# A change to a kernel

A Trainium2 kernel in Tile. Each change is traced through the code before it is run; then its result is given, and at the end why.

## The inputs

From the reference program:

~~~python
D_MODEL = 2048
BATCH = 1
SEQ = 256
DEPTH = 1
CHUNK = 64
Q_BLOCK = 128
N_MIXERS = 3
RMS_EPS = 1e-6
SB_HEADS = 16
SB_HEAD_DIM = D_MODEL // SB_HEADS
HG_HEADS = 16
HG_KEY_DIM = D_MODEL // HG_HEADS
HG_VAL_DIM = D_MODEL // HG_HEADS
HG_WIDTH = HG_HEADS * HG_KEY_DIM
MLA_HEADS = 16
MLA_NOPE = 128
MLA_ROPE = 64
MLA_V = 128
MLA_Q_RANK = 768
MLA_KV_RANK = 512
ROPE_THETA = 10000.0
D_FF = 4 * D_MODEL
LEFT_CHUNKS = 8
BAND = LEFT_CHUNKS + 1
MIX_WIDTH = D_MODEL
ATTN_WIDTH = MIX_WIDTH // 2
POOL_WIDTH = MIX_WIDTH - ATTN_WIDTH
HEAD_DIM = 128
N_HEADS = ATTN_WIDTH // HEAD_DIM
REL_CLIP = 128
POOL_WINDOWS = (2, 4, 8, 16)
N_POOL_GROUPS = len(POOL_WINDOWS)
POOL_GROUP = POOL_WIDTH // N_POOL_GROUPS
IN_WIDTH = 3 * ATTN_WIDTH + POOL_WIDTH
D_FF_2 = 5632
CONV_WIDTH = 3
NORM_EPS = 1e-6
_drawn_inputs = setup_inputs
def setup_inputs(seed=0):
    out = dict(first_inputs(seed))
    for name, value in second_inputs(seed + 1).items():
        if name != "x":
            out[name + "_2"] = value
    return out
def setup_inputs(seed=0):
    import zlib
    import numpy as np
    out = dict(_drawn_inputs(seed))
    spreads = {}
    factors = {'norm_mix': 3.372,
     'norm_mlp': 2.848,
     'pre_mix_g_2': 3.315,
     'rel_bias_2': 4.647,
     'pool_scale_2': 3.78,
     'post_mix_g_2': 3.456,
     'pre_ffn_g_2': 3.311,
     'conv_b_2': 6.974,
     'post_ffn_g_2': 4.804}
    for name, (base, spread) in spreads.items():
        noise = np.random.default_rng([zlib.crc32(name.encode()), seed]).standard_normal(out[name].shape)
        drawn = base * np.exp(spread * noise) if base else spread * noise
        out[name] = __import__('jax').numpy.asarray(drawn.astype(out[name].dtype))
    for name, factor in factors.items():
        out[name] = (out[name] * factor).astype(out[name].dtype)
    return out
~~~

## The kernel

This version passes the check below.

~~~python
from contextlib import ExitStack
import concourse.bass as bass
import concourse.tile as tile
from concourse import mybir
from concourse._compat import with_exitstack
from concourse.masks import make_identity
F32 = mybir.dt.float32
F32R = mybir.dt.float32r
AF = mybir.ActivationFunctionType
ALU = mybir.AluOpType
AX = mybir.AxisListType
P = 128
T = 256
D = 2048
KD = D // P
NC = D // 512
HEADS1 = 16
HEADS2 = 8
NQ = 4
F2 = 5632
FC = 4
FT = F2 // P // FC
FTILES = 2 * FC * FT
EPS = 1e-6
RING = 50
GROUP = 8
BLK = 128
CHUNK = 64
HALVES = (slice(0, 256), slice(256, 512))
class Unit:
    def __init__(self, src, blocks, width, mm, evac):
        self.src = src
        self.blocks = blocks
        self.width = width
        self.mm = mm
        self.evac = evac
        self.acc = None
        self.halves = []
    def w(self, j):
        for a, b, hi, lo in self.halves:
            if a <= j < b:
                s = slice((j - a) * self.width, (j - a + 1) * self.width)
                return hi[:, s], lo[:, s]
        raise IndexError(j)
@with_exitstack
def tile_two_blocks(ctx: ExitStack, tc: tile.TileContext, xT, x_tok, w_q_k, w_v, w_o, w1, w2,
                    w_q_k2, w_u2, w_v2, w_pool, w_o2, w_up, w_down,
                    g_mix, vecs, g_fin, g_post, g_post2, rel, out):
    nc = tc.nc
    V, A, G, PE = nc.vector, nc.scalar, nc.gpsimd, nc.tensor
    const = ctx.enter_context(tc.tile_pool(name="const", bufs=1))
    wp = ctx.enter_context(tc.tile_pool(name="wp", bufs=3))
    ring = ctx.enter_context(tc.tile_pool(name="ring", bufs=RING))
    tmp = ctx.enter_context(tc.tile_pool(name="tmp", bufs=1))
    psa = ctx.enter_context(tc.tile_pool(name="psa", bufs=4, space=bass.MemoryType.PSUM))
    psx = ctx.enter_context(tc.tile_pool(name="psx", bufs=4, space=bass.MemoryType.PSUM))
    def slot(dt, name):
        return ring.tile([P, 512], dt, tag="slot", name=name)
    def t256(name):
        return tmp.tile([P, T], F32, tag="t256", name=name, bufs=10)
    def t384(name):
        return tmp.tile([P, 384], F32, tag="t384", name=name, bufs=6)
    def small(name):
        return tmp.tile([P, 8], F32, tag="small", name=name, bufs=10)
    def rbt(name):
        return tmp.tile([P, T], F32, tag="rb", name=name, bufs=2)
    def aux(name):
        return psx.tile([P, 512], F32, tag="aux", name=name)
    def accum(name):
        return psa.tile([P, 512], F32, tag="acc", name=name)
    units = []
    tasks = {}
    queue = {}
    late = {}
    hurried = set()
    clock = [0]
    st = {}
    def at(step, place, fn):
        tasks.setdefault((step, place), []).append(fn)
    def run(step, place):
        for fn in tasks.pop((step, place), []):
            fn()
    def later(n, fn):
        if st.get("now"):
            fn()
        else:
            queue.setdefault(clock[0] + n, []).append(fn)
    def hold(first, n, step=None, place="A"):
        for k in range(first, first + n):
            late[k] = (first + n if step is None else step, place)
    def hi_copy(dst, src, scale=1.0):
        A.activation(out=dst[:, 0:T], in_=src, func=AF.Copy, scale=scale)
    def lo_copy(dst, src):
        V.tensor_tensor(out=dst[:, T:2 * T], in0=src, in1=dst[:, 0:T].bitcast(F32), op=ALU.subtract)
    def lo_scaled(dst, src, g):
        V.scalar_tensor_tensor(out=dst[:, T:2 * T], in0=src, scalar=g,
                               in1=dst[:, 0:T].bitcast(F32), op0=ALU.mult, op1=ALU.subtract)
    def load(i):
        u = units[i]
        n = u.blocks * u.width
        u.raw = wp.tile([P, 2048], F32, tag="raw", name=f"raw{i}", bufs=3)
        nc.sync.dma_start(out=u.raw[:, 0:n], in_=u.src)
    def halves(i):
        u = units[i]
        b0 = (u.blocks + 1) // 2
        for a, b in ((0, b0), (b0, u.blocks)):
            hi = wp.tile([P, 1024], F32R, tag="hi", name=f"hi{i}_", bufs=6)
            lo = wp.tile([P, 1024], F32R, tag="lo", name=f"lo{i}_", bufs=6)
            u.halves.append((a, b, hi, lo))
            yield a * u.width, b * u.width, hi, lo
    def split(i, eng=V):
        raw = units[i].raw
        for a, b, hi, lo in halves(i):
            hi, lo = hi[:, 0:b - a], lo[:, 0:b - a]
            A.activation(out=hi, in_=raw[:, a:b], func=AF.Copy)
            yield lambda a=a, b=b, hi=hi, lo=lo: eng.tensor_tensor(
                out=lo, in0=raw[:, a:b], in1=hi.bitcast(F32), op=ALU.subtract)
    def block(u, j, op, first, last):
        hi, lo = u.w(j)
        if last:
            PE.matmul(u.acc[:, 0:T], lhsT=lo, rhs=op[:, 0:T], start=False, stop=False)
            PE.matmul(u.acc, lhsT=hi, rhs=op, start=False, stop=True)
        else:
            PE.matmul(u.acc, lhsT=hi, rhs=op, start=first, stop=False)
            PE.matmul(u.acc[:, 0:T], lhsT=lo, rhs=op[:, 0:T], start=False, stop=False)
    def features(u, ops, order=None, part=None):
        order = range(u.blocks) if order is None else order
        a, b = part or (0, len(order))
        n = len(order)
        if a == 0:
            u.acc = accum("acc")
        def lead(k):
            PE.matmul(u.acc, lhsT=u.w(order[k])[0], rhs=ops[order[k]], start=k == 0, stop=k == n - 1)
        def rest(k):
            PE.matmul(u.acc[:, 0:T], lhsT=u.w(order[k])[1], rhs=ops[order[k]][:, 0:T], start=False, stop=False)
        for g in range(a, b, GROUP):
            some = range(g, min(g + GROUP, b))
            for f in ((rest, lead) if b == n and some[-1] == n - 1 and g else (lead, rest)):
                for k in some:
                    f(k)
    def pair(i, ops, order, tail, mid=None, end=None):
        u, v = units[i], units[i + 1]
        n = len(order)
        features(u, ops, order, (0, n - tail))
        if mid:
            mid()
        features(v, ops, order, (0, n - tail))
        features(u, ops, order, (n - tail, n))
        features(v, ops, order, (n - tail, n))
        if end:
            end()
    def keep_warm(n):
        ps = aux("ps_warm")
        for _ in range(n):
            PE.matmul(ps[:, 0:P], lhsT=ones, rhs=ones, start=True, stop=True)
    def nothing(u):
        pass
    def tokens(some, accs, first, last, one_by_one):
        wide = [slice(0, 512)]
        todo = [(n, k, t, c) for n, (u, _) in enumerate(some) for k in range(u.blocks)
                for t in range(2) for c in (HALVES if len(accs) > 2 and t else wide)]
        if one_by_one:
            todo.sort(key=lambda x: (x[2], x[3].start))
        for n, k, t, c in todo:
            u, ops = some[n]
            hi, lo = u.w(k)
            xh = ops[k][:, t * P:(t + 1) * P]
            xl = ops[k][:, T + t * P:T + (t + 1) * P]
            acc = accs[2][:, c] if c.start else accs[t][:, c]
            PE.matmul(acc, lhsT=xh, rhs=hi[:, c], start=first and n == k == 0, stop=False)
            PE.matmul(acc, lhsT=xh, rhs=lo[:, c], start=False, stop=False)
            PE.matmul(acc, lhsT=xl, rhs=hi[:, c], start=False,
                      stop=last and n == len(some) - 1 and k == u.blocks - 1)
    def token_units(srcs, ops, evac, apart=0):
        accs = []
        at_k = 0
        i0, n = len(units), len(srcs)
        def mine(j, at_k):
            u = units[i0 + j]
            return u, [ops[at_k + k] for k in range(u.blocks)]
        for j, (src, nk) in enumerate(srcs):
            def mm(u, j=j, at_k=at_k):
                if j == 0:
                    accs.extend(accum("acc") for _ in range(3 if apart else 2))
                if j < n - apart:
                    tokens([mine(j, at_k)], accs, j == 0, j == n - 1, False)
                elif j == n - apart:
                    ks = [at_k + sum(x[1] for x in srcs[j:m]) for m in range(j, n)]
                    tokens([mine(j + m, k) for m, k in enumerate(ks)], accs, j == 0, True, True)
            def ev(u, j=j):
                if j == n - 1:
                    evac(accs)
            units.append(Unit(src, nk, 512, mm, ev))
            at_k += nk
    def whole(u):
        t = t256("half")
        A.activation(out=t, in_=u.acc[:, T:2 * T], func=AF.Copy)
        return t
    def squares(src, col):
        junk = slot(F32, "junk")[:, 0:src.shape[-1]]
        A.activation(out=junk, in_=src, func=AF.Square, accum_out=col)
    def root(src, dst):
        A.activation(out=dst, in_=src, func=AF.Ln, scale=1.0 / D, bias=eps)
        A.activation(out=dst, in_=dst, func=AF.Exp, scale=-0.5)
    def diag(col):
        dg = t256("diag")
        for t in range(2):
            V.tensor_scalar(out=dg[:, t * P:(t + 1) * P], in0=ident, scalar1=col[:, t:t + 1],
                            scalar2=None, op0=ALU.mult)
        return dg
    def spread(name):
        st[name] = rbt(name)
        ps = aux("ps_rb")
        PE.matmul(ps[:, 0:T], lhsT=ones, rhs=st[name + "_d"], start=True, stop=True)
        A.activation(out=st[name], in_=ps[:, 0:T], func=AF.Copy)
    def column_root(cols, dst):
        v = small("v")
        V.tensor_reduce(out=v[:, 0:1], in_=cols, axis=AX.X, op=ALU.add)
        root(v[:, 0:1], dst)
    def factor_of(c, rb, col):
        for t in range(2):
            column_root(c[:, 4 * t:4 * t + 4], c[:, 8 + t:9 + t])
        st[col] = c[:, 8:10]
        st[rb + "_d"] = diag(st[col])
    def columns(name):
        st[name] = const.tile([P, 16], F32, name=name)
        return st[name]
    resT = {}
    turned = {}
    def turn(n):
        for b in range(2):
            ps = aux("ps_turn")
            for t in range(2):
                for c in range(2):
                    f = 2 * b + c
                    PE.transpose(ps[:, c * T + t * P:c * T + (t + 1) * P],
                                 resT[n, t][:, f * P:(f + 1) * P], ident)
            turned[n, b] = ps
    def operands(ops, n, gain, order=(0, 1, 2, 3)):
        for f in order:
            m = 4 * n + f
            ops[m] = slot(F32R, "a")
            src, g = turned[n, f // 2][:, (f % 2) * T:(f % 2 + 1) * T], gains[gain][:, m:m + 1]
            hi_copy(ops[m], src, g)
            lo_scaled(ops[m], src, g)
    xin = []
    res = []
    def res_of(m):
        return res[m // 2][:, (m % 2) * T:(m % 2 + 1) * T]
    qk = {}
    zz = {}
    A1 = {}
    o1 = {}
    V1 = {}
    def evac_scaled(store, h, part, r):
        def f(u):
            if part == 0:
                store[h] = slot(F32, "qk")
            t = whole(u)
            def by_factor():
                V.tensor_tensor(out=store[h][:, part * T:(part + 1) * T], in0=t, in1=st[r], op=ALU.mult)
            def g():
                V.tensor_tensor(out=t, in0=u.acc[:, 0:T], in1=t, op=ALU.add)
                if r in st:
                    by_factor()
                else:
                    unscaled.append(by_factor)
            later(1, g)
        return f
    unscaled = []
    def scale_some(n):
        for fn in unscaled[0:n]:
            fn()
        del unscaled[0:n]
    def mm_start(u):
        for k, v in enumerate(units[0:4]):
            v.acc = accum("acc") if k < 2 else aux("acc")
        for n in range(4):
            for v in units[0:4]:
                some = range(4 * n, 4 * n + 4)
                for k in some:
                    PE.matmul(v.acc, lhsT=v.w(k)[0], rhs=xin[k], start=k == 0, stop=False)
                for k in some:
                    PE.matmul(v.acc[:, 0:T], lhsT=v.w(k)[1], rhs=xin[k][:, 0:T], start=False, stop=k == KD - 1)
    def mm_spread(rb, ops):
        def f(u):
            features(u, ops, None, (0, KD // 2))
            spread(rb)
            features(u, ops, None, (KD // 2, KD))
        return f
    SPREAD1 = 7
    for h in range(HEADS1):
        for part in range(2):
            i = len(units)
            mm = (mm_start if i == 0 else nothing if i < 4 else
                  mm_spread("rb1", xin) if i == SPREAD1 else (lambda u: features(u, xin)))
            units.append(Unit(w_q_k[h, part], KD, BLK, mm, evac_scaled(qk, h, part, "rb1")))
    for k in range(4):
        hold(k, 1, 4 + k // 3, "ABC"[k % 3])
    for t in range(2):
        at(2 + t, "B", lambda t=t: load_tokens(t))
        for n in range(NC):
            at(5 + t, ("ABCC", "BBCC")[t][n], lambda n=n, t=t: squares(resT[n, t], st["c1"][:, 4 * t + n:4 * t + n + 1]))
    at(4, "B", lambda: load_vectors())
    at(9, "C", lambda: prepare())
    at(SPREAD1, "A", lambda: factor_of(st["c1"], "rb1", "col1"))
    for k in range(4):
        at(SPREAD1 + 1 + k // 3, "ABC"[k % 3], lambda: scale_some(2))
    def sb_scores(h):
        ps = aux("ps_z")
        q, k = qk[h][:, 0:T], qk[h][:, T:2 * T]
        PE.matmul(ps[:, 0:T], lhsT=k[:, 0:P], rhs=q, start=True, stop=True)
        PE.matmul(ps[:, T:T + P], lhsT=k[:, P:T], rhs=q[:, P:T], start=True, stop=True)
        zz[h] = ps
    def later_only(ap, fill):
        d = ap[:, 0:384].rearrange("p (b q) -> p b q", b=3)[:, 0:3:2, :]
        G.affine_select(out=d, in_=d, pattern=[[0, 2], [1, P]], compare_op=ALU.is_gt,
                        fill=fill, base=0, channel_multiplier=-1)
    scale = float(P) ** -0.5
    def sb_chain(h):
        z, e = t384("z"), t384("e")
        V.tensor_scalar(out=z, in0=zz[h][:, 0:384], scalar1=scale, scalar2=None, op0=ALU.mult)
        V.scalar_tensor_tensor(out=e, in0=z, scalar=-1.0, in1=z, op0=ALU.mult, op1=ALU.min)
        zz[h] = (z, e)
        def a():
            A.activation(out=e, in_=e, func=AF.Exp)
            A.activation(out=e, in_=e, func=AF.Ln, bias=1.0)
            later(1, b)
        def b():
            V.scalar_tensor_tensor(out=e, in0=z, scalar=0.0, in1=e, op0=ALU.max, op1=ALU.add)
            later_only(e, 0.0)
            later(1, c)
        def c():
            hi, lo = slot(F32R, "sp_hi"), slot(F32R, "sp_lo")
            A.activation(out=hi[:, 0:384], in_=e, func=AF.Copy)
            zz[h] = (z, e, hi, lo)
            later(1, d)
        def d():
            _, _, hi, lo = zz[h]
            V.tensor_tensor(out=lo[:, 0:384], in0=e, in1=hi[:, 0:384].bitcast(F32), op=ALU.subtract)
        later(1, a)
    def sb_sums(h):
        z, sp, hi, lo = zz[h]
        ps = aux("ps_s")
        PE.matmul(ps[:, 0:384], lhsT=tri, rhs=hi[:, 0:384], start=True, stop=False)
        PE.matmul(ps[:, 0:384], lhsT=tri, rhs=lo[:, 0:384], start=False, stop=False)
        PE.matmul(ps[:, P:T], lhsT=ones, rhs=sp[:, T:384], start=False, stop=True)
        zz[h] = (z, ps)
    def sb_chain_c(h):
        z, ps = zz.pop(h)
        a = slot(F32, "A1")
        V.tensor_tensor(out=z, in0=z, in1=ps[:, 0:384], op=ALU.subtract)
        later_only(z, -1e30)
        A1[h] = a
        later(1, lambda: A.activation(out=a[:, 0:384], in_=z, func=AF.Exp))
    for h in range(HEADS1):
        s = max(2 * h, SPREAD1 - 1 + 3 * h // 2)
        at(s + 2, "E", lambda h=h: sb_scores(h))
        at(s + 3, "A", lambda h=h: sb_chain(h))
        at(s + 4, "E", lambda h=h: sb_sums(h))
        at(s + 5, "A", lambda h=h: sb_chain_c(h))
    def evac_values(vt, c, col):
        def f(accs):
            vt[c] = []
            for t in range(2):
                v = slot(F32, "V")
                A.activation(out=v, in_=accs[t], func=AF.Copy, scale=st[col][:, t:t + 1])
                vt[c].append(v)
        return f
    def attend(h, probs, vt, o):
        c, d = h // 4, (h % 4) * P
        ps = aux("ps_o")
        PE.matmul(ps[:, 0:T], lhsT=vt[c][0][:, d:d + P], rhs=probs[h][:, 0:T], start=True, stop=False)
        PE.matmul(ps[:, P:T], lhsT=vt[c][1][:, d:d + P], rhs=probs[h][:, T:384], start=False, stop=True)
        o[h] = ps
    def attend_out(h, o):
        t, ps = slot(F32R, "o"), o[h]
        hi_copy(t, ps[:, 0:T])
        later(1, lambda: lo_copy(t, ps[:, 0:T]))
        o[h] = t
    BV1 = len(units)
    for c in range(4):
        token_units([(w_v[c, j], 4) for j in range(4)], xin, evac_values(V1, c, "col1"))
    for c in range(3):
        for j in range(4):
            s = BV1 + 4 * c + 4 + j
            at(s, "E", lambda h=4 * c + j: attend(h, A1, V1, o1))
            at(s + 1, "A", lambda h=4 * c + j: attend_out(h, o1))
    a2 = {}
    a4 = {}
    def evac_residual(n, then=None):
        def f(accs):
            for t in range(2):
                V.tensor_tensor(out=resT[n, t], in0=accs[t], in1=resT[n, t], op=ALU.add)
            if then:
                later(1, lambda: then(n))
        return f
    def squares2(n):
        for t in range(2):
            squares(resT[n, t], st["c2"][:, 4 * t + n:4 * t + n + 1])
    BO1 = len(units)
    at(BO1, "A", lambda: columns("c2"))
    for j in range(4):
        at(BO1 + j // 2, "E", lambda h=12 + j: attend(h, A1, V1, o1))
        at(BO1 + j // 2 + 1, "A", lambda h=12 + j: attend_out(h, o1))
    for n in range(NC):
        token_units([(w_o[n, j], 4) for j in range(4)], o1, evac_residual(n, squares2))
        if n < NC - 1:
            at(len(units), "E", lambda n=n: turn(n))
            at(len(units) + 1, "A", lambda n=n: operands(a2, n, "mlp"))
    def last_turn(ops, gain, then):
        def f():
            turn(NC - 1)
            operands(ops, NC - 1, gain)
            then()
        return f
    hid = {}
    def evac_hidden(f):
        def g(u):
            t, w = whole(u), t256("sq_relu")
            def h():
                V.tensor_tensor(out=t, in0=u.acc[:, 0:T], in1=t, op=ALU.add)
                V.scalar_tensor_tensor(out=t, in0=t, scalar=0.0, in1=st["rb2"], op0=ALU.max, op1=ALU.mult)
                later(1, square)
            def square():
                A.activation(out=w, in_=t, func=AF.Square)
                hid[f] = slot(F32R, "hid")
                hi_copy(hid[f], w)
                later(1, lambda: lo_copy(hid[f], w))
            later(1, h)
        return g
    def pairs(first, ops, n, tail, mid=None, end=None):
        def f(m):
            if m == 0:
                return lambda u: pair(first, ops, list(range(n)), tail, mid, end)
            if m == 1:
                return nothing
            return lambda u: features(u, ops)
        hold(first, 2)
        hurried.add(first - 1)
        return f
    def last_sums(n):
        for t in range(2):
            r, w, i = resT[n, t], slot(F32, "w"), 4 * t + n
            st["normed", n, t] = w
            squares(r, st["c3"][:, i:i + 1])
            V.tensor_tensor(out=w, in0=r, in1=bc[n], op=ALU.mult)
            squares(w, st["c4"][:, i:i + 1])
    bc = []
    def broadcast(src):
        bc.clear()
        for n in range(NC):
            t = slot(F32, "gain")
            nc.gpsimd.dma_start(out=t, in_=src[:, n * 512:(n + 1) * 512])
            bc.append(t)
    for q in range(NQ):
        last = q == NQ - 1
        if q == 0:
            mm = pairs(len(units), a2, KD, 4, last_turn(a2, "mlp", lambda: factor_of(st["c2"], "rb2", "col2")),
                       lambda: spread("rb2"))
        else:
            mm = lambda f: (lambda u: features(u, a2))
        for f in range(KD):
            units.append(Unit(w1[q, f], KD, BLK, mm(f), evac_hidden(f)))
        if last:
            at(len(units), "A", lambda: (broadcast(g_fin), columns("c3"), columns("c4")))
        for n in range(NC):
            token_units([(w2[q, n, j], 4) for j in range(4)], hid, evac_residual(n, last_sums if last else None))
            if last and n < NC - 1:
                at(len(units), "E", lambda n=n: turn(n))
                at(len(units) + 1, "A", lambda n=n: operands(a4, n, "both"))
    B2 = len(units)
    def factor34():
        c, s, w = small("col34"), small("s4"), small("w4")
        for t in range(2):
            column_root(st["c3"][:, 4 * t:4 * t + 4], c[:, t:t + 1])
            V.tensor_reduce(out=s[:, t:t + 1], in_=st["c4"][:, 4 * t:4 * t + 4], axis=AX.X, op=ALU.add)
        st["col3"], st["col34"] = c, c[:, 4:6]
        V.tensor_tensor(out=c[:, 2:4], in0=c[:, 0:2], in1=c[:, 0:2], op=ALU.mult)
        V.tensor_tensor(out=w[:, 0:2], in0=s[:, 0:2], in1=c[:, 2:4], op=ALU.mult)
        root(w[:, 0:2], w[:, 2:4])
        V.tensor_tensor(out=c[:, 4:6], in0=c[:, 0:2], in1=w[:, 2:4], op=ALU.mult)
        st["rb34_d"] = diag(c[:, 4:6])
    def normed(n):
        for t in range(2):
            resT[n, t] = st.pop(("normed", n, t))
            A.activation(out=resT[n, t], in_=resT[n, t], func=AF.Copy, scale=st["col3"][:, t:t + 1])
    for n in range(NC):
        at(B2 + 4 + 2 * n, "B", lambda n=n: normed(n))
    qk2 = {}
    ss = {}
    P2 = {}
    o2 = {}
    V2 = {}
    mm = pairs(len(units), a4, KD, 4, last_turn(a4, "both", factor34), lambda: spread("rb34"))
    for h in range(HEADS2):
        for part in range(2):
            units.append(Unit(w_q_k2[h, part], KD, BLK, mm(2 * h + part), evac_scaled(qk2, h, part, "rb34")))
    def ca_scores(h):
        ps = aux("ps_s2")
        q, k = qk2[h][:, 0:T], qk2[h][:, T:2 * T]
        PE.matmul(ps[:, 0:P], lhsT=q[:, 0:P], rhs=k[:, 0:P], start=True, stop=True)
        PE.matmul(ps[:, P:384], lhsT=q[:, P:T], rhs=k, start=True, stop=True)
        b = tmp.tile([P, 384], F32, tag="bias", name="bias", bufs=2)
        nc.sync.dma_start(out=b, in_=rel[h])
        G.memset(b[0:CHUNK, CHUNK:P], -1e30)
        G.memset(b[0:CHUNK, P + 3 * CHUNK:384], -1e30)
        ss[h] = (ps, b)
    tiles = ((0, P), (P, 384))
    def ca_chain(h):
        ps, b = ss[h]
        s, c = t384("s"), small("mx")
        ss[h] = s
        V.scalar_tensor_tensor(out=s, in0=ps[:, 0:384], scalar=scale, in1=b, op0=ALU.mult, op1=ALU.add)
        for n, (x0, x1) in enumerate(tiles):
            V.tensor_reduce(out=c[:, n:n + 1], in_=s[:, x0:x1], axis=AX.X, op=ALU.max, negate=True)
        def e():
            for n, (x0, x1) in enumerate(tiles):
                A.activation(out=s[:, x0:x1], in_=s[:, x0:x1], func=AF.Exp, bias=c[:, n:n + 1],
                             accum_out=c[:, 2 + n:3 + n])
            later(1, f)
        def f():
            V.reciprocal(out=c[:, 4:6], in_=c[:, 2:4])
            for n, (x0, x1) in enumerate(tiles):
                V.tensor_scalar(out=s[:, x0:x1], in0=s[:, x0:x1], scalar1=c[:, 4 + n:5 + n],
                                scalar2=None, op0=ALU.mult)
        later(1, e)
    def ca_turn(h):
        s = ss[h]
        ps = aux("ps_pt")
        for n in range(3):
            PE.transpose(ps[:, n * P:(n + 1) * P], s[:, n * P:(n + 1) * P], ident)
        ss[h] = ps
    def ca_keep(h):
        p = slot(F32, "P2")
        A.activation(out=p[:, 0:384], in_=ss.pop(h)[:, 0:384], func=AF.Copy)
        P2[h] = p
    for h in range(HEADS2):
        s = B2 + max(2 * h, 1)
        at(s + 2, "E", lambda h=h: ca_scores(h))
        at(s + 3, "A", lambda h=h: ca_chain(h))
        at(s + 4, "E", lambda h=h: ca_turn(h))
        at(s + 5, "A", lambda h=h: ca_keep(h))
    BU = len(units)
    pooled = {}
    def counts():
        st["inv"] = []
        for n in range(2):
            iv = slot(F32, "inv")
            for k in range(2):
                w = 2 << (2 * n + k)
                V.memset(iv[:, k * T:(k + 1) * T], 1.0 / w)
                V.tensor_scalar(out=pos[:, 16:32], in0=pos[:, 0:16], scalar1=float(w), scalar2=None, op0=ALU.min)
                V.reciprocal(out=iv[:, k * T:k * T + 16], in_=pos[:, 16:32])
            st["inv"].append(iv)
    at(BU, "C", counts)
    def padded(name):
        return tmp.tile([P, 16 + T], F32, tag="pad", name=name, bufs=3)
    def evac_u(m):
        def f(u):
            g = m // 2
            t, x = whole(u), padded("u")
            G.memset(x[:, 0:16], 0.0)
            def sums():
                V.tensor_tensor(out=t, in0=u.acc[:, 0:T], in1=t, op=ALU.add)
                V.tensor_tensor(out=x[:, 16:16 + T], in0=t, in1=st["rb34"], op=ALU.mult)
                y = padded("y")
                G.tensor_tensor(out=y[:, 2:272], in0=x[:, 2:272], in1=x[:, 1:271], op=ALU.add)
                for k in range(1, g + 1):
                    w, sh = padded("w"), 1 << k
                    G.tensor_tensor(out=w[:, 2 * sh:272], in0=y[:, 2 * sh:272], in1=y[:, sh:272 - sh], op=ALU.add)
                    y = w
                mean = t256("mean")
                G.tensor_tensor(out=mean, in0=y[:, 16:272],
                                in1=st["inv"][g // 2][:, (g % 2) * T:(g % 2 + 1) * T], op=ALU.mult)
                G.tensor_tensor(out=mean, in0=mean, in1=x[:, 16:272], op=ALU.subtract)
                pooled[m] = slot(F32R, "pooled")
                def keep():
                    hi_copy(pooled[m], mean)
                    later(1, lambda: lo_copy(pooled[m], mean))
                later(3, keep)
            later(1, sums)
        return f
    for m in range(8):
        units.append(Unit(w_u2[m], KD, BLK, lambda u: features(u, a4), evac_u(m)))
    BV2 = len(units)
    token_units([(w_v2[0, j], 4) for j in range(4)], a4, evac_values(V2, 0, "col34"))
    def mm_pool(u):
        for g in range(4):
            ps = aux("ps_pool")
            for dt in range(2):
                half = ps[:, dt * T:(dt + 1) * T]
                for kt in range(2):
                    hi, lo = u.w(g * 4 + kt * 2 + dt)
                    op = pooled[2 * g + kt]
                    PE.matmul(half, lhsT=hi, rhs=op[:, 0:T], start=kt == 0, stop=False)
                    PE.matmul(half, lhsT=hi, rhs=op[:, T:2 * T], start=False, stop=False)
                    PE.matmul(half, lhsT=lo, rhs=op[:, 0:T], start=False, stop=kt == 1)
            for dt in range(2):
                m = 2 * g + dt
                half, by = ps[:, dt * T:(dt + 1) * T], gains["pool"][:, m:m + 1]
                o2[8 + m] = slot(F32R, "p")
                hi_copy(o2[8 + m], half, by)
                lo_scaled(o2[8 + m], half, by)
    units.append(Unit(w_pool, 16, BLK, mm_pool, nothing))
    token_units([(w_v2[1, j], 4) for j in range(4)], a4, evac_values(V2, 1, "col34"))
    BO2 = len(units)
    for h in range(8):
        s = BV2 + 4 + h if h < 4 else BO2
        at(s, "E", lambda h=h: attend(h, P2, V2, o2))
        at(s + 1, "A", lambda h=h: attend_out(h, o2))
    class Ordered:
        def __getitem__(self, k):
            return o2[(k + 8) % 16]
    mg = {}
    def evac_o2(n):
        def f(accs):
            if n == 0:
                st["c5"] = const.tile([P, 16], F32, name="c5")
            c = st["c5"]
            for t in range(2):
                mg[n, t] = slot(F32, "m")
                parts = [accs[1][:, HALVES[0]], accs[-1][:, HALVES[1]]]
                if n < NC - 1 or t == 0:
                    squares(accs[t], c[:, 4 * t + n:4 * t + n + 1])
                else:
                    for x, part in enumerate(parts):
                        squares(part, c[:, 7 + x:8 + x])
                if n == NC - 1:
                    column_root(c[:, 4 * t:4 + 5 * t], c[:, 9 + t:10 + t])
                if n == NC - 1 and t == 1:
                    join(2, 0)
                if n < NC - 1 or t == 0:
                    V.tensor_tensor(out=mg[n, t], in0=accs[t], in1=bc[n], op=ALU.mult)
                if n == NC - 1 and t == 0:
                    join(0, 0)
                    join(1, 0)
            st["last_m"] = parts
        return f
    def join(n, t):
        r = resT[n, t]
        V.scalar_tensor_tensor(out=r, in0=mg[n, t], scalar=st["c5"][:, 9 + t:10 + t], in1=r,
                               op0=ALU.mult, op1=ALU.add)
    at(BO2, "A", lambda: broadcast(g_post))
    for n in range(NC):
        token_units([(w_o2[n, j], 4) for j in range(4)], Ordered(), evac_o2(n), 1 if n == NC - 1 else 0)
    BF = len(units)
    a6 = {}
    def mm_first(u):
        three = units[BF:BF + 3]
        parts = split(BF + 2, G)
        c6 = columns("c6")
        def operands6(n):
            operands(a6, n, "ffn", (0, 2, 1, 3))
        def products(n, some):
            for k in (0, 2, 1, 3):
                for v in some:
                    block(v, 4 * n + k, a6[4 * n + k], n == k == 0, n == k == 3)
        for v in three:
            v.acc = accum("acc")
        two, third = three[0:2], three[2:3]
        keep_warm(9)
        join(0, 1)
        turn(0)
        join(1, 1)
        operands6(0)
        turn(1)
        next(parts)()
        products(0, two)
        join(2, 1)
        operands6(1)
        turn(2)
        next(parts)()
        products(1, two)
        for part, half in zip(st["last_m"], HALVES):
            V.tensor_tensor(out=mg[NC - 1, 1][:, half], in0=part, in1=bc[NC - 1][:, half], op=ALU.mult)
        join(3, 0)
        join(3, 1)
        products(0, third)
        operands6(2)
        turn(3)
        products(2, two)
        products(1, third)
        operands6(3)
        products(3, two[0:1])
        products(3, two[1:2])
        products(2, third)
        products(3, third)
        def squares6(n):
            for t in range(2):
                squares(resT[n, t], c6[:, 4 * t + n:4 * t + n + 1])
        for n in range(NC):
            at(BF + 1, "ABCC"[n], lambda n=n: squares6(n))
        at(BF + 2, "A", lambda: factor_of(c6, "rb6", "col6"))
    ff = {}
    gate = {}
    K_TANH = 0.7978845608028654
    def conv(u, n, then):
        t, c = whole(u), t256("c")
        def f():
            V.tensor_tensor(out=t, in0=u.acc[:, 0:T], in1=t, op=ALU.add)
            V.tensor_tensor(out=t, in0=t, in1=st["rb6"], op=ALU.mult)
            later(1, g)
        def g():
            A.activation(out=c, in_=t, func=AF.Identity, bias=cw[:, 4 * n + 3:4 * n + 4],
                         scale=cw[:, 4 * n + 2:4 * n + 3])
            later(1, h)
        def h():
            V.scalar_tensor_tensor(out=c[:, 1:T], in0=t[:, 0:T - 1], scalar=cw[:, 4 * n + 1:4 * n + 2],
                                   in1=c[:, 1:T], op0=ALU.mult, op1=ALU.add)
            V.scalar_tensor_tensor(out=c[:, 2:T], in0=t[:, 0:T - 2], scalar=cw[:, 4 * n:4 * n + 1],
                                   in1=c[:, 2:T], op0=ALU.mult, op1=ALU.add)
            later(1, lambda: then(c))
        later(1, f)
    def evac_gate(n, f):
        def then(c):
            s = t256("s")
            A.activation(out=s, in_=c, func=AF.Square)
            def a():
                V.tensor_scalar(out=s, in0=s, scalar1=0.044715 * K_TANH, scalar2=K_TANH, op0=ALU.mult, op1=ALU.add)
                G.tensor_tensor(out=s, in0=s, in1=c, op=ALU.mult)
                later(1, b)
            def b():
                A.activation(out=s, in_=s, func=AF.Tanh)
                later(1, d)
            def d():
                gate[f] = t256("gate")
                V.scalar_tensor_tensor(out=gate[f], in0=s, scalar=1.0, in1=c, op0=ALU.add, op1=ALU.mult)
            later(1, a)
        return lambda u: conv(u, n, then)
    def evac_up(n, f):
        def then(c):
            G.tensor_tensor(out=c, in0=gate.pop(f), in1=c, op=ALU.mult)
            def keep():
                ff[f] = slot(F32R, "ff")
                hi_copy(ff[f], c)
                later(1, lambda: lo_copy(ff[f], c))
            later(1, keep)
        return lambda u: conv(u, n, then)
    ya = {}
    def evac_down(fc, n):
        def f(accs):
            last = fc == FC - 1
            if last and n == 0:
                st["c7"] = const.tile([P, 16], F32, name="c7")
            if last and n == NC - 1:
                return end(accs)
            for t in range(2):
                if fc == 0:
                    ya[n, t] = slot(F32, "y")
                    A.activation(out=ya[n, t], in_=accs[t], func=AF.Copy)
                    continue
                y = ya[n, t]
                V.tensor_tensor(out=y, in0=accs[t], in1=y, op=ALU.add)
                if last:
                    c = st["c7"]
                    later(1, lambda y=y, t=t: squares(y, c[:, 4 * t + n:4 * t + n + 1]))
                    later(2, lambda y=y: V.tensor_tensor(out=y, in0=y, in1=bc[n], op=ALU.mult))
        return f
    def end(accs):
        c = st["c7"]
        n = NC - 1
        sq = [[c[:, 3:4]], [c[:, 7:8], c[:, 8:9]]]
        factor, known, dg = [c[:, 9:10], c[:, 10:11]], c[:, 11:14], t256("diag")[:, 0:P]
        def more(x, src, dst):
            V.tensor_scalar(out=dst, in0=src, scalar1=1.0 / D, scalar2=known[:, x:x + 1], op0=ALU.mult, op1=ALU.add)
        def raise_to(t, src, x):
            A.activation(out=factor[t], in_=src, func=AF.Ln, scale=1.0 / D, bias=known[:, x:x + 1])
            A.activation(out=factor[t], in_=factor[t], func=AF.Exp, scale=-0.5)
        def add(t, part, acc, col):
            y = ya[n, t][:, part]
            V.tensor_tensor(out=y, in0=acc[:, part], in1=y, op=ALU.add)
            squares(y, col)
        def result(m, t):
            y = ya[m, t]
            V.scalar_tensor_tensor(out=y, in0=y, scalar=factor[t], in1=resT[m, t], op0=ALU.mult, op1=ALU.add)
            store(nc.sync, y, m, t)
        def store(queue, y, m, t):
            queue.dma_start(out=out[t * P:(t + 1) * P, m * 512:(m + 1) * 512], in_=y)
        def gained(t):
            V.tensor_tensor(out=ya[n, t], in0=ya[n, t], in1=bc[n], op=ALU.mult)
        for t in range(2):
            V.tensor_reduce(out=known[:, t:t + 1], in_=c[:, 4 * t:4 * t + 3], axis=AX.X, op=ALU.add)
        V.tensor_scalar(out=known[:, 0:2], in0=known[:, 0:2], scalar1=1.0 / D, scalar2=EPS, op0=ALU.mult, op1=ALU.add)
        add(0, slice(0, 512), accs[0], sq[0][0])
        raise_to(0, sq[0][0], 0)
        gained(0)
        add(1, HALVES[0], accs[1], sq[1][0])
        for m in (1, 2, 3):
            result(m, 0)
        more(1, sq[1][0], known[:, 2:3])
        ps = aux("ps_end")
        PE.matmul(ps, lhsT=ident, rhs=resT[0, 1], start=True, stop=False)
        add(1, HALVES[1], accs[2], sq[1][1])
        result(0, 0)
        raise_to(1, sq[1][1], 2)
        gained(1)
        keep_warm(7)
        V.tensor_scalar(out=dg, in0=ident, scalar1=factor[1], scalar2=None, op0=ALU.mult)
        PE.matmul(ps, lhsT=dg, rhs=ya[0, 1], start=False, stop=True)
        y = slot(F32, "y_end")
        A.activation(out=y, in_=ps, func=AF.Copy)
        store(nc.scalar, y, 0, 1)
        for m in (1, 2, 3):
            result(m, 1)
    nth = 0
    for fc in range(FC):
        for f in range(FT):
            for part in range(2):
                n = part * FC * FT + fc * FT + f
                mm = (mm_first if nth == 0 else nothing if nth < 3 else
                      mm_spread("rb6", a6) if nth == 3 else (lambda u: features(u, a6)))
                units.append(Unit(w_up[n], KD, BLK, mm, (evac_up if part else evac_gate)(n, f)))
                nth += 1
        if fc == FC - 1:
            at(len(units), "A", lambda: broadcast(g_post2))
            at(len(units) + 6, "A", lambda: A.preload_act_table_set("natural_log_exp_and_others"))
        for n in range(NC):
            w = w_down[fc, n]
            token_units([(w[:, a * 512:min(a + 4, FT) * 512], min(4, FT - a)) for a in range(0, FT, 4)],
                        ff, evac_down(fc, n), 2 if fc == FC - 1 and n == NC - 1 else 0)
    for n in range(4):
        hold(BF + n, 1, BF + 3 + n % 2, "C")
    gains = {}
    with tc.manual_schedule():
        g1 = const.tile([P, KD], F32, name="g1")
        A.dma_start(out=g1, in_=g_mix)
        for n in range(KD // 2):
            res.append(slot(F32, "res"))
        early = [[slot(F32, "raw0") for n in range(4)] for i in range(2)]
        for i in range(2, 5):
            units[i].raw = wp.tile([P, 2048], F32, tag="raw", name=f"raw{i}", bufs=3)
        ones = const.tile([P, P], F32, name="ones")
        V.memset(ones, 1.0)
        keep_warm(9)
        A.preload_act_table_set("natural_log_exp_and_others")
        def first_raw(i, n):
            return early[i][n] if i < 2 else units[i].raw[:, n * 512:(n + 1) * 512]
        for n in range(4):
            for m in range(4):
                if m < 2:
                    x = 2 * n + m
                    nc.sync.dma_start(out=res[x], in_=xT[:, x * 512:(x + 1) * 512])
                nc.sync.dma_start(out=first_raw(m, n), in_=units[m].src[:, n * 512:(n + 1) * 512])
        nc.sync.dma_start(out=units[4].raw, in_=units[4].src)
        columns("c1")
        vec = const.tile([P, 4 * KD + 8 + 4 * FTILES], F32, name="vec")
        for n, nm in enumerate(("mlp", "fin", "pre", "ffn")):
            gains[nm] = vec[:, n * KD:(n + 1) * KD]
        gains["mix"], gains["pool"] = g1, vec[:, 4 * KD:4 * KD + 8]
        cw = vec[:, 4 * KD + 8:4 * KD + 8 + 4 * FTILES]
        ident = const.tile([P, P], F32, name="ident")
        tri = const.tile([P, P], F32R, name="tri")
        tri32 = slot(F32, "tri32")[:, 0:P]
        eps = const.tile([P, 1], F32, name="eps")
        pos = const.tile([P, 32], F32, name="pos")
        posi = const.tile([P, 16], mybir.dt.int32, name="posi")
        both = const.tile([P, KD], F32, name="both")
        make_identity(nc, ident)
        G.memset(eps, EPS)
        G.affine_select(out=tri32, in_=ones, pattern=[[-1, P]], compare_op=ALU.is_ge, fill=0.0,
                        base=0, channel_multiplier=1)
        V.tensor_copy(out=tri, in_=tri32)
        G.iota(posi, pattern=[[1, 16]], base=1, channel_multiplier=0)
        for i in range(3):
            list(halves(i))
        for n in range(4):
            units[3].halves.append((4 * n, 4 * n + 4, slot(F32R, "hi3"), slot(F32R, "lo3")))
        def first_split(i, n):
            part = slice(0, 512) if i == 3 else slice((n % 2) * 512, (n % 2 + 1) * 512)
            _, _, hi, lo = units[i].halves[n if i == 3 else n // 2]
            A.activation(out=hi[:, part], in_=first_raw(i, n), func=AF.Copy)
            V.tensor_tensor(out=lo[:, part], in0=first_raw(i, n), in1=hi[:, part].bitcast(F32), op=ALU.subtract)
        for n in range(4):
            for k in range(4 * n, 4 * n + 4):
                x = slot(F32R, "xin")
                hi_copy(x, res_of(k), g1[:, k:k + 1])
                lo_scaled(x, res_of(k), g1[:, k:k + 1])
                xin.append(x)
                for i in ((0,), (), (), (1, 2, 3))[k % 4]:
                    first_split(i, n)
        gains["both"] = both
        def load_tokens(t):
            for n in range(NC):
                resT[n, t] = slot(F32, "resT")
                nc.sync.dma_start(out=resT[n, t], in_=x_tok[t * P:(t + 1) * P, n * 512:(n + 1) * 512])
        def load_vectors():
            nc.sync.dma_start(out=vec, in_=vecs)
        def prepare():
            up = cw[:, 2 * FTILES:4 * FTILES]
            V.tensor_scalar(out=up, in0=up, scalar1=0.5, scalar2=None, op0=ALU.mult)
            V.tensor_copy(out=pos[:, 0:16], in_=posi)
            V.tensor_tensor(out=both, in0=gains["fin"], in1=gains["pre"], op=ALU.mult)
        n = len(units)
        rest = None
        for i, u in enumerate(units):
            parts = iter(()) if i < 2 or i + 2 >= n or i + 2 == BF + 2 else split(i + 2)
            for p, place in enumerate("ABC"):
                clock[0] = 100 + 3 * i + p
                if rest:
                    rest()
                for fn in queue.pop(clock[0], []):
                    fn()
                for k in range(max(0, i - 4), i):
                    if late.get(k, (k + 1, "A")) == (i, place):
                        st["now"] = k in hurried
                        units[k].evac(units[k])
                        st["now"] = False
                run(i, place)
                if p == 0 and 1 < i < n - 3:
                    load(i + 3)
                rest = next(parts, None)
            u.mm(u)
            run(i, "E")
        units[n - 1].evac(units[n - 1])
def _blocks(w, kt, nt):
    return w.reshape(kt, P, nt, P).transpose(2, 1, 0, 3)
def _rows(w, kt, nc):
    return w.reshape(4, kt // 4, P, nc, 512).transpose(3, 0, 2, 1, 4)
def _gain(g):
    return g.reshape(-1, P).T
def kernel(**inputs):
    import numpy as np
    import concourse.bacc as bacc
    from concourse.bass_utils import run_bass_kernel_spmd as launch
    a = {k: np.asarray(v) for k, v in inputs.items()}
    x = a["x"][0]
    wq = a["sb_w_qkv"][0]
    wi = a["w_in_2"][0]
    aw = D // 2
    w2 = a["mlp_w2"][0].reshape(NQ, D, D)
    wo2 = a["w_o_2"][0]
    rb = a["rel_bias_2"][0]
    conv = np.concatenate([a["conv_w_2"][0], a["conv_b_2"][0][None]], 0)
    conv = conv.reshape(4, FTILES, P).transpose(2, 1, 0).reshape(P, -1)
    q, k = np.arange(P)[:, None], np.arange(T)[None, :]
    far = np.clip(np.concatenate([q - k[:, 0:P], q + P - k], 1), -128, 128) + 128
    arrays = {
        "xT": x.T.reshape(KD, P, T).transpose(1, 0, 2),
        "x_tok": x,
        "w_q_k": np.stack([_blocks(wq[:, 0:D], KD, 16), _blocks(wq[:, D:2 * D], KD, 16)], 1),
        "w_v": _rows(wq[:, 2 * D:], KD, 4),
        "w_o": _rows(a["sb_w_o"][0], KD, NC),
        "w1": _blocks(a["mlp_w1"][0], KD, 64).reshape(NQ, KD, P, KD, P),
        "w2": np.stack([_rows(w2[q], KD, NC) for q in range(NQ)]),
        "w_q_k2": np.stack([_blocks(wi[:, 0:aw], KD, 8), _blocks(wi[:, aw:2 * aw], KD, 8)], 1),
        "w_u2": _blocks(wi[:, 3 * aw:], KD, 8),
        "w_v2": _rows(wi[:, 2 * aw:3 * aw], KD, 2),
        "w_pool": a["pool_w_2"][0].reshape(4, 2, P, 256).transpose(2, 0, 1, 3),
        "w_o2": _rows(np.concatenate([wo2[aw:], wo2[:aw]], 0), KD, NC),
        "w_up": _blocks(a["w_up_2"][0], KD, FTILES),
        "w_down": a["w_down_2"][0].reshape(FC, FT, P, NC, 512).transpose(0, 3, 2, 1, 4),
        "g_mix": _gain(a["norm_mix"][0]),
        "vecs": np.concatenate([_gain(a["norm_mlp"][0]), _gain(a["final_norm"]), _gain(a["pre_mix_g_2"][0]),
                                _gain(a["pre_ffn_g_2"][0]), _gain(a["pool_scale_2"].reshape(-1)), conv], 1),
        "g_fin": np.broadcast_to(a["final_norm"], (P, D)),
        "g_post": np.broadcast_to(a["post_mix_g_2"][0], (P, D)),
        "g_post2": np.broadcast_to(a["post_ffn_g_2"][0], (P, D)),
        "rel": rb[:, far],
    }
    flat = {"xT": 0, "w_q_k": 2, "w_v": 2, "w_o": 2, "w1": 2, "w2": 3, "w_q_k2": 2, "w_u2": 1, "w_v2": 2,
            "w_pool": 0, "w_o2": 2, "w_up": 1, "w_down": 2}
    for name, lead in flat.items():
        w = arrays[name]
        arrays[name] = w.reshape(*w.shape[:lead], P, -1)
    arrays = {"in_" + k: np.ascontiguousarray(v) for k, v in arrays.items()}
    nc = bacc.Bacc("TRN2", target_bir_lowering=False, num_devices=1)
    args = [nc.dram_tensor(k, v.shape, mybir.dt.from_np(v.dtype), kind="ExternalInput").ap()
            for k, v in arrays.items()]
    out = nc.dram_tensor("out", (T, D), F32, kind="ExternalOutput").ap()
    with tile.TileContext(nc) as tc:
        tile_two_blocks(tc, *args, out)
    r = launch(nc, [arrays], core_ids=[0])
    return r.results[0]["out"].reshape(1, T, D)
~~~

## The check

Each version is built for the chip and then run in the instruction-level simulator with its race detector on. The run must end, and the outputs must be finite and agree with the reference within bounds. A version can fail by a data race, a semaphore race, a deadlock, NaN or inf, wrong values, a read of memory that it has not written, or a refusal by the build. The simulator fills memory that was never written with NaN and refuses most reads of bytes that still belong to an earlier tile. Tile gives a tile its slot at its first write; tiles of one tag take their slots in the order in which the code first writes them, while other ready work may be reordered; a deadlock over slots is found when the kernel is built.

## Change 1, to the kernel above

~~~diff
--- before.py
+++ after.py
@@ -628,8 +628,6 @@
                         squares(part, c[:, 7 + x:8 + x])
                 if n == NC - 1:
                     column_root(c[:, 4 * t:4 + 5 * t], c[:, 9 + t:10 + t])
-                if n == NC - 1 and t == 1:
-                    join(2, 0)
                 if n < NC - 1 or t == 0:
                     V.tensor_tensor(out=mg[n, t], in0=accs[t], in1=bc[n], op=ALU.mult)
                 if n == NC - 1 and t == 0:
@@ -637,9 +635,9 @@
                     join(1, 0)
             st["last_m"] = parts
         return f
-    def join(n, t):
-        r = resT[n, t]
-        V.scalar_tensor_tensor(out=r, in0=mg[n, t], scalar=st["c5"][:, 9 + t:10 + t], in1=r,
+    def join(n, t, part=slice(0, 512)):
+        r = resT[n, t][:, part]
+        V.scalar_tensor_tensor(out=r, in0=mg[n, t][:, part], scalar=st["c5"][:, 9 + t:10 + t], in1=r,
                                op0=ALU.mult, op1=ALU.add)
     at(BO2, "A", lambda: broadcast(g_post))
     for n in range(NC):
@@ -652,21 +650,40 @@
         c6 = columns("c6")
         def operands6(n):
             operands(a6, n, "ffn", (0, 2, 1, 3))
-        def products(n, some):
-            for k in (0, 2, 1, 3):
+        def products(n, some, ks=(0, 2, 1, 3)):
+            for k in ks:
+                m = 4 * n + k
                 for v in some:
-                    block(v, 4 * n + k, a6[4 * n + k], n == k == 0, n == k == 3)
+                    PE.matmul(v.acc, lhsT=v.w(m)[0], rhs=a6[m], start=m == 0, stop=False)
+                for v in some:
+                    PE.matmul(v.acc[:, 0:T], lhsT=v.w(m)[1], rhs=a6[m][:, 0:T], start=False, stop=m == KD - 1)
+        def turn_one(n, b, t):
+            if (n, b) not in turned_now:
+                turned_now[n, b] = turned[n, b] = aux("ps_turn")
+            ps = turned[n, b]
+            for c in range(2):
+                f = 2 * b + c
+                PE.transpose(ps[:, c * T + t * P:c * T + (t + 1) * P], resT[n, t][:, f * P:(f + 1) * P], ident)
+        turned_now = {}
         for v in three:
             v.acc = accum("acc")
         two, third = three[0:2], three[2:3]
-        keep_warm(9)
-        join(0, 1)
-        turn(0)
+        for n in range(2):
+            for b in range(2):
+                turn_one(n, b, 0)
+        keep_warm(4)
+        for b, half in enumerate(HALVES):
+            join(0, 1, half)
+            turn_one(0, b, 1)
+        join(2, 0)
+        operands(a6, 0, "ffn", (0, 2))
         join(1, 1)
-        operands6(0)
-        turn(1)
+        operands(a6, 0, "ffn", (1, 3))
+        products(0, two, (0, 2))
+        for b in range(2):
+            turn_one(1, b, 1)
         next(parts)()
-        products(0, two)
+        products(0, two, (1, 3))
         join(2, 1)
         operands6(1)
         turn(2)
~~~

### Trace

1. The diff, hunk by hunk.
 - `evac_o2`: the call `join(2, 0)` for `n == NC - 1 and t == 1` is removed.
 - `join`: it takes a `part` slice, default `slice(0, 512)`, applied to `resT[n, t]` and `mg[n, t]`.
 - `products`: it takes `ks`. `block` is replaced by hi matmuls for all of `some`, then lo matmuls, with start at `m == 0` and stop at `m == KD - 1` on the lo.
 - `turn_one(n, b, t)`: new. It takes one `aux("ps_turn")` per (n, b), kept in `turned_now` and `turned`, and transposes one token half into it.
 - Head of `mm_first`: four `turn_one` calls with t=0 for n=0,1 and b=0,1, then `keep_warm(4)` in place of `keep_warm(9)`. Then come half joins with `turn_one(0, b, 1)`, `join(2, 0)`, operands 0 and 2, `join(1, 1)`, operands 1 and 3, `products(0, two, (0, 2))`, `turn_one(1, b, 1)`, the first split part and `products(0, two, (1, 3))`. Tags touched: "aux" (4 PSUM banks), "acc" (4 banks), "slot" (ring).

2. Moved `join(2, 0)`. It needs `mg[2, 0]`, written in the evacuation of group n=2, and `c5[:, 9]`, written by `column_root` at t=0 of n=3. The evacuation of unit BF-1 runs at step BF place "A", since `late.get(k, (k + 1, "A"))` has no entry for it, and `u.mm(u)` of BF comes after. The first reader of the joined `resT[2, 0]` is `turn(2)`, after `join(2, 1)`. It closes with `join(2, 0)` standing before `turn(2)`.

3. `resT[0, 0]` and `resT[1, 0]` are read by the first four `turn_one` calls. `join(0, 0)` and `join(1, 0)` still run at t=0 in `evac_o2`, at step BF place "A". The transposes therefore read joined values.

4. `join` with `part`. For `HALVES[0]`, `r = resT[0, 1][:, 0:256]`, and `mg[0, 1][:, 0:256]` has the same shape. `turn_one(0, 0, 1)` reads f=0,1, columns 0:256, which the first half join has written. `turn_one(0, 1, 1)` reads 256:512 after the second. The scalar `c5[:, 10]` was written at t=1. `mg[0, 1]` was written in group n=0. `in0` and `in1` are SBUF tensors of [128, 256] on VectorE, which is legal. This closes.

5. `turned_now` is assigned after the `def` of `turn_one` but before its first call, so the closure resolves. `turned[0, 0]` is overwritten by the new tile, and its old value from the previous residual was consumed long before.

6. `products` flags. `products(0, two, (0, 2))` begins at m=0 with `start=True` over all 512 columns of `v.acc`. Next come lo m=0, m=2, and later m=1, m=3, all without start. In group 3 the order 0,2,1,3 ends on m=15, whose lo matmul has `stop=True` on columns 0:256. Columns 256:512 end on a matmul without stop. The Trainium skill's PSUM page says `last_mm` behaves as 0x0, and `mm_start` has the same flag form. The sum has the same terms: hi·hi, hi·lo, lo·hi. Is a clear of bits by one v over another possible? Each `v.acc` is its own bank, so no.

7. Operand order. `operands(a6, 0, "ffn", (0, 2))` reads `turned[0, 0][:, 0:256]` and `turned[0, 1][:, 0:256]`. Both token halves of each are written by then: t=0 by the opening loop, t=1 by the half loop. `products(0, two, (0, 2))` uses `a6[0]` and `a6[2]` only. `(1, 3)` follows `operands(a6, 0, "ffn", (1, 3))`. Still four ring slots per n.

8. "acc" banks. The last token group has three accumulators, as `apart` is 1. `accs[1]` and `accs[2]` stay live in `st["last_m"]` until the tensor_tensor pair after `products(1, two)`. The accumulators of `two` take the other two banks. `third` is first written after that pair, in `products(0, third)`. The split of `products(0, two)` does not alter this. It closes.

9. "aux" banks. `psx` has `bufs=4`, and every `aux` tile is [128, 512] F32 under tag "aux". By first write at the head of `mm_first`:
 - `turn_one(0, 0, 0)`: turned[0,0], slot 1.
 - `turn_one(0, 1, 0)`: turned[0,1], slot 2.
 - `turn_one(1, 0, 0)`: turned[1,0], slot 3.
 - `turn_one(1, 1, 0)`: turned[1,1], slot 4.
 - `keep_warm(4)`: `ps = aux("ps_warm")`, first write `PE.matmul(ps[:, 0:P], ...)`, a fifth tile.
 Can any of the four be free at that point? turned[0,0] is written again by `turn_one(0, 0, 1)` and read by the operands for f=0 and f=1. turned[0,1] is likewise written by `turn_one(0, 1, 1)` and read for f=2,3. turned[1,0] and turned[1,1] are written by `turn_one(1, b, 1)` and read by `operands6(1)`. All of these stand after `keep_warm(4)`. A tile's release depends on all its accessors, so none of the four is released before the fifth first write.

10. Is that a cycle? The warm matmul on TensorE waits for a slot. The earliest release, turned[0,0], needs the transposes of `turn_one(0, 0, 1)`, which stand behind the warm matmul on the same TensorE stream. The ScalarE and VectorE readers of that tile need those transposes too. The kernel body runs inside `with tc.manual_schedule():`, so the written order is taken as the engine order. The warm matmul then waits for an instruction behind it.

11. Could a scheduler escape by hoisting? `turn_one(0, b, 1)` is no first write of an "aux" tile, so a freely reordering scheduler could move it, then the operands, ahead of the warm matmul. The name `manual_schedule` and the careful hand placement of `third` after the `last_m` reads in step 8 argue that no such hoist is made here. In the earlier text `keep_warm(9)` came first: ps_warm, then two turned tiles, then two more after `operands6(0)`, and ps_warm needed nothing later, so strict order always found a slot.

12. Remaining places. Before BF, the last "aux" users are `attend` for h=4..7 at BO2 with `attend_out` at BO2+1, long released. That leaves exactly four slots, not five. After the head, `turn(2)` would take slots of turned[0,*], released by group 0 operands, so no second fault is seen. `next(parts)()` still runs twice, before `products(0, third)`.

13. Weighing. Data, flags and operand legality hold. The one fault is the fifth "aux" tile in `keep_warm(4)` while four half-filled turned tiles await later TensorE transposes. In written order it is certain, and the build should meet it as a slot deadlock. The forecast is a deadlock; the only doubt is whether the schedule may hoist the later transposes.

Verdict before the run: it deadlocks (chance of passing: 5 in 100).

### Result

The version deadlocked.

~~~text
DeadlockException: Deadlock detected!
Tile raw246_12051 (needed by I-12052, InstDMACopy from kernel.py::102) is waiting for a slot of tag 'raw' of pool 'wp' (bufs=3); all of that tag's slots are held by raw243_11737, raw244_11802, raw245_12018.
Tile ps_warm_11820 (needed by I-11821, InstMatmult from kernel.py::155) is waiting for a slot of tag 'aux' of pool 'psx' (bufs=4); all of that tag's slots are held by ps_turn_11808, ps_turn_11811, ps_turn_11814, ps_turn_11817.
If the tiles on a line above must be live at the same time, raise bufs= for their tag or give some of them another tag.
  line 988, in kernel: with tile.TileContext(nc) as tc:
~~~

## Trying a fix

Steps 9 and 10 found it: `ps_warm_11820` is the fifth tile of tag `aux`, whose 4 slots are held by `ps_turn_11808`, `ps_turn_11811`, `ps_turn_11814` and `ps_turn_11817`. The `raw246_12051` line follows from that stall. The warm tile must take its slot before all four are half filled.

~~~diff
--- before.py
+++ after.py
@@ -669,8 +669,8 @@
             v.acc = accum("acc")
         two, third = three[0:2], three[2:3]
+        keep_warm(4)
         for n in range(2):
             for b in range(2):
                 turn_one(n, b, 0)
-        keep_warm(4)
         for b, half in enumerate(HALVES):
             join(0, 1, half)
~~~

`ps_warm` has no later reader, so its slot frees after its own four matmuls. Three turned tiles take the other slots and `turned[1, 1]` can take the warm one. `turn(2)` then needs only tiles whose transposes and readers are already issued. The early transposes, half joins and split products stay. The remaining risk is a fault hidden behind the deadlock, in the ring or in the new stop flags; neither count nor the form in `mm_start` points to one. Chance of passing: 91 in 100.

The patched version passed the check.

The run confirms that the build finds a slot for every tile in the new order and that the outputs pass the simulator check; the patched version was not run on a chip. The patch cures the fault for the check. It gives up the place of the four warm matmuls between the early transposes and the half joins. Calling `keep_warm(4)` between the n=0 and n=1 transposes would also leave it a slot.

## Why change 1 failed

The deciding rule is that, with the written order kept on each engine, fewer than `bufs` tiles of a tag may still await an instruction that stands behind the first write of the tag's next tile on that write's engine; here four did, and `bufs` is 4. It comes from the code and the message. Before the change, `keep_warm(9)` stood ahead of every turned tile, so the warm tile always found a free slot and gave it back after its own matmuls. Every turned tile was also filled within one call of `turn`.

On a chip. The build stops while the instructions are being ordered, so no program exists and nothing reaches a chip.

The trace in hindsight. The forecast was right. Steps 9 and 10 decided it, and both hold. Step 11 rested on an inference, from the name `manual_schedule` and from hand placement, that the later transposes are not hoisted; the result bears it out for this version. The trace did not foresee the `raw` line, which follows from the same stall. The half joins, the flags in `products` and the moved `join(2, 0)` all stand in the patched version, so its run supports them together, none of them alone.

To carry over. When transposes are moved ahead so that several PSUM tiles are opened half filled, go through the first writes of that tag in order, short-lived warm-up tiles included. At each one, count the earlier tiles that still need an instruction behind it on the same engine; with the written order kept, there must be fewer than `bufs`. A warm-up tile written first is already free by this count, which is why the patched order has room for five tiles in four slots.
